# A change to a kernel

A Trainium2 kernel in Tile. Each change is traced through the code before it is run; then its result is given, and at the end why.

## The inputs

From the reference program:

~~~python
D_MODEL = 1024
BATCH = 1
SEQ = 2048
DEPTH = 1
D_MIX = 2 * D_MODEL
M_WIDTH = D_MIX // 2
M_HEADS = 4
M_HD = M_WIDTH // M_HEADS
M_CHUNK = 64
CONV_K = 4
A_WIDTH = D_MIX - M_WIDTH
A_HEADS = 8
A_VHD = A_WIDTH // A_HEADS
A_QKD = A_VHD // 2
Q_BLOCK = 128
N_BUCKETS = 32
MAX_DIST = 128
EPS = 1e-6
SPLIT_SIZES = (M_WIDTH, M_WIDTH, M_WIDTH, M_WIDTH, M_WIDTH, M_HEADS, M_HEADS,
               A_WIDTH, A_WIDTH, A_WIDTH, A_WIDTH)
D_IN = 5 * M_WIDTH + 2 * M_HEADS + 4 * A_WIDTH
kernel_name = "hymba_mlstm_diffattn_hybrid"
_drawn_inputs = setup_inputs
def setup_inputs(seed: int = 0) -> dict:
    key = jax.random.key(seed)
    ks = jax.random.split(key, 20)
    f32 = jnp.float32
    nrm = lambda k, s: jax.random.normal(k, s, f32)
    return {
        "x": nrm(ks[0], (BATCH, SEQ, D_MODEL)),
        "c": nrm(ks[1], (BATCH, D_MODEL)),
        "norm_w": 1.0 + 0.02 * nrm(ks[2], (DEPTH, D_MODEL)),
        "w_ada": 0.3 * D_MODEL ** -0.5 * nrm(ks[3], (DEPTH, D_MODEL, 3 * D_MODEL)),
        "b_ada": 0.01 * nrm(ks[4], (DEPTH, 3 * D_MODEL)),
        "w_in": D_MODEL ** -0.5 * nrm(ks[5], (DEPTH, D_MODEL, D_IN)),
        "b_i": 0.1 * nrm(ks[6], (DEPTH, M_HEADS)),
        "b_f": jnp.linspace(3.0, 6.0, M_HEADS, dtype=f32)[None, :] + 0.1 * nrm(ks[7], (DEPTH, M_HEADS)),
        "conv_q_w": CONV_K ** -0.5 * nrm(ks[8], (DEPTH, CONV_K, M_WIDTH)),
        "conv_k_w": CONV_K ** -0.5 * nrm(ks[9], (DEPTH, CONV_K, M_WIDTH)),
        "m_norm_w": 1.0 + 0.02 * nrm(ks[10], (DEPTH, M_WIDTH)),
        "lambda_q1": 0.1 * nrm(ks[11], (DEPTH, A_QKD)),
        "lambda_k1": 0.1 * nrm(ks[12], (DEPTH, A_QKD)),
        "lambda_q2": 0.1 * nrm(ks[13], (DEPTH, A_QKD)),
        "lambda_k2": 0.1 * nrm(ks[14], (DEPTH, A_QKD)),
        "a_norm_w": 1.0 + 0.02 * nrm(ks[15], (DEPTH, A_VHD)),
        "rel_bias": 0.5 * nrm(ks[16], (N_BUCKETS, A_HEADS)),
        "w_out": D_MIX ** -0.5 * nrm(ks[17], (DEPTH, D_MIX, D_MODEL)),
        "final_norm_w": 1.0 + 0.02 * nrm(ks[18], (D_MODEL,)),
    }
def setup_inputs(seed=0):
    import zlib
    import numpy as np
    out = dict(_drawn_inputs(seed))
    spreads = {}
    factors = {'norm_w': 8.0,
     'b_ada': 8.0,
     'b_i': 200.0,
     'b_f': 2.739,
     'conv_q_w': 4.28,
     'conv_k_w': 4.174,
     'm_norm_w': 150.683,
     'lambda_q1': 6.966,
     'lambda_k1': 8.0,
     'lambda_q2': 8.0,
     'lambda_k2': 8.0,
     'a_norm_w': 120.134,
     'rel_bias': 5.043,
     'final_norm_w': 25.344}
    for name, (base, spread) in spreads.items():
        noise = np.random.default_rng([zlib.crc32(name.encode()), seed]).standard_normal(out[name].shape)
        drawn = base * np.exp(spread * noise) if base else spread * noise
        out[name] = __import__('jax').numpy.asarray(drawn.astype(out[name].dtype))
    for name, factor in factors.items():
        out[name] = (out[name] * factor).astype(out[name].dtype)
    return out
~~~

## The kernel

This version passes the check below. Parts that the changes do not touch are left out, as marked.

~~~python
import heapq
import numpy as np
import concourse.bass as bass
import concourse.tile as tile
from concourse import mybir
F32 = mybir.dt.float32
F32R = mybir.dt.float32r
AF = mybir.ActivationFunctionType
ALU = mybir.AluOpType
AX = mybir.AxisListType
PSUM = bass.MemoryType.PSUM
DRAM = bass.MemoryType.DRAM
P = 128
S = 2048
D = 1024
NT = S // P
KT = D // P
MH = 4
MD = 256
AH = 8
EPS = 1e-6
BIG = 1e30
C_MQ, C_MK, C_MV, C_MO, C_MZ, C_MI = 0, 1024, 2048, 3072, 4096, 5120
C_AQ = 5128
C_AK, C_AV, C_AZ = C_AQ + 1024, C_AQ + 2048, C_AQ + 3072
def bucket_table():
# ... lines 27 to 30 left out
    b = np.where(n < 16, n, large)
    t = np.zeros((33, 384), np.float32)
    for xx in range(383):
        nn = 255 - xx
        if nn >= 0:
            t[b[nn], xx] = 1.0
        else:
            t[32, xx] = 1.0
    t[32, 383] = 1.0
    return t
NR = 36864
NF = 14888
ATT = 16384
W0 = 28672
MST = 8192
SML = 10272
RAW = 11296
TMP = 13344
def shaped(a, shape):
    if len(shape) == 2:
        return a.rearrange("p (a b) -> p a b", a=shape[0])
    if len(shape) == 3:
        return a.rearrange("p (a b c) -> p a b c", a=shape[0], b=shape[1])
    return a
class Lane:
    def __init__(self, prog, name):
        self.prog, self.name = prog, name
    def __getattr__(self, method):
        def note(*args, **kwargs):
            self.prog.note(self.name, method, args, kwargs)
        return note
class Program:
    LANES = ("tensor", "vector", "scalar", "gpsimd", "sync")
    CELL = {"SB": 32, "PSUM": 512, "DRAM": 512}
    SELF = {"tensor": 0.0, "vector": 130.0, "scalar": 150.0, "gpsimd": 130.0, "sync": 0.0}
    CROSS = {"tensor": 420.0, "vector": 180.0, "scalar": 200.0, "gpsimd": 180.0, "sync": 100.0}
    def __init__(self):
        self.ops = []
        self.wrote, self.read = {}, {}
        self.hold = None
        for n in self.LANES:
            setattr(self, n, Lane(self, n))
# ... lines 73 to 100 left out
    def width(ap):
        n = 1
        for d in ap.shape[1:]:
            n *= d
        return n
# ... lines 106 to 156 left out
        ops = self.ops
# ... lines 158 to 203 left out
    def issue(self, nc):
        for k in self.order():
            lane, method, args, kwargs = self.ops[k][:4]
            getattr(getattr(nc, lane), method)(*args, **kwargs)
class K:
    def __init__(self, tc, ins, out):
        self.tc = tc
        self.nc = Program()
        self.i = ins
        self.out = out
    def r(self, off, shape):
        return shaped(self.ar[:, off:off + int(np.prod(shape))], shape)
    def f(self, off, shape, dt=F32, parts=P):
        a = self.af[0:parts, off:off + int(np.prod(shape))]
        return shaped(a if dt is F32 else a.bitcast(dt), shape)
    def split(self, hi, lo, src, scale=1.0, lo_eng=None):
        nc = self.nc
        nc.scalar.activation(hi, src, AF.Copy, scale=scale)
        hf = hi.bitcast(F32)
        if scale == 1.0:
            (lo_eng or nc.vector).tensor_tensor(lo, src, hf, op=ALU.subtract)
        else:
            nc.vector.scalar_tensor_tensor(lo, src, scale, hf, op0=ALU.mult, op1=ALU.subtract)
    def build(self):
        tc, nc = self.tc, self.nc
        with tc.tile_pool(name="cst", bufs=1) as cst, \
             tc.tile_pool(name="ps", bufs=1, space=PSUM) as ps, \
             tc.tile_pool(name="dr", bufs=1, space=DRAM) as dr, \
# ... lines 232 to 234 left out
            self.ar = cst.tile([P, NR], F32R, name="ar")
            self.af = cst.tile([P, NF], F32, name="af")
            self.banks()
            self.constants()
            self.columns()
            self.load_x(0)
            for g in range(4):
                self.adaln(g)
                at = len(nc.ops) - 1
                self.make_h(0, (2 * g, 2 * g + 1))
            nc.hold = at
            self.load_x(1)
            self.make_h(1)
            self.spill_h(0)
            self.spill_h(1)
            self.phase_a(0)
            self.gate_rows(0)
            self.late_constants()
            self.bias_tiles()
            self.out_gate()
            self.load_x(2)
            self.load_x(3)
            self.make_h(2)
            self.make_h(3)
            self.spill_h(2)
            self.spill_h(3)
            self.attention(0)
            self.phase_a(1)
            self.gate_rows(1)
            self.gates()
            self.attention(1)
            self.phase_m(0)
            self.phase_m(1)
            self.mlstm()
            self.out_proj()
            nc.issue(tc.nc)
    def scratch(self):
        dr = self.dr
        def d(name, shape):
            return dr.tile(shape, F32, name=name)
        self.dQ = [d(f"dQ{h}", [2, P, S]) for h in range(AH)]
# ... lines 276 to 282 left out
        self.dG = [d(f"dG{t}", [P, 8, 512]) for t in range(4)]
        self.dH = [d(f"dH{t}", [2, P, KT, 512]) for t in range(4)]
        self.dC = [d(f"dC{t}", [P, 8, 512]) for t in range(4)]
        self.dB = d("dB", [P, D])
        self.dT = [d(f"dT{h}", [P * 513]) for h in range(AH)]
        self.dM = d("dM", [64, P])
    def banks(self):
        ps = self.ps
        self.ring = {
            "S": [ps.tile([P, 1024], F32, name=f"ps_S{j}") for j in range(2)],
            "tr": [ps.tile([P, 512], F32, name="ps_tr")],
            "pv": [ps.tile([P, 512], F32, name="ps_pv")],
            "pj": [ps.tile([P, 512], F32, name=f"ps_pj{j}") for j in range(2)],
        }
        self.ring["mm"] = [t[:, j * 512:(j + 1) * 512] for t in self.ring["S"] for j in range(2)]
        self.ring["hh"] = self.ring["mm"] + self.ring["tr"] + self.ring["pv"]
        self.turn = {t: 0 for t in self.ring}
    def psum(self, tag, name=None):
        r = self.ring[tag]
        self.turn[tag] += 1
        return r[self.turn[tag] % len(r)]
    def constants(self):
        nc, cst = self.nc, self.cst
        from concourse.masks import make_identity
        self.ident = cst.tile([P, P], F32, name="ident")
        make_identity(self.tc.nc, self.ident)
        self.ones = cst.tile([P, P], F32, name="ones")
        nc.gpsimd.memset(self.ones, 1.0)
        self.half = cst.tile([P, 8], F32, name="half")
        nc.gpsimd.memset(self.half, -0.5)
        self.tri = cst.tile([P, P], F32, name="tri")
        nc.gpsimd.affine_select(self.tri, self.ones, pattern=[[1, P]], compare_op=ALU.is_ge,
                                fill=0.0, base=0, channel_multiplier=-1)
        self.hst = cst.tile([P, 3, NT], F32, name="hst")
        self.halo = cst.tile([P, 16, 3], F32, name="halo")
        nc.gpsimd.memset(self.halo, 0.0)
    def late_constants(self):
        nc, cst = self.nc, self.cst
        cw = self.cols[:, 104:168]
        nc.vector.tensor_scalar(cw[:, 0:32], cw[:, 0:32], 1.0 / 64.0, None, op0=ALU.mult)
        self.cw = cw.rearrange("p (j k c) -> p j k c", j=2, k=4)
        self.mnw = self.cols[:, 96:104]
        nc.vector.tensor_scalar(self.mnw, self.mnw, 0.25, None, op0=ALU.mult)
        self.anw = self.cols[:, 168:169]
        nc.vector.tensor_scalar(self.anw, self.anw, 0.4, None, op0=ALU.mult)
        self.bif = cst.tile([P, 8], F32, name="bif")
        nc.sync.dma_start(out=self.bif[:, 0:4], in_=self.i["b_i"][0:1, :].to_broadcast([P, 4]))
        nc.sync.dma_start(out=self.bif[:, 4:8], in_=self.i["b_f"][0:1, :].to_broadcast([P, 4]))
        lq = self.f(MST, [4, 64])
        for j, nm in enumerate(("lambda_q1", "lambda_k1", "lambda_q2", "lambda_k2")):
            nc.sync.dma_start(out=lq[:, j, :], in_=self.i[nm][0:1, :].to_broadcast([P, 64]))
        lt = self.f(MST + 256, [2, 64])
        ls = cst.tile([P, 2], F32, name="ls")
        self.nlam = cst.tile([P, 1], F32, name="nlam")
        for j in range(2):
            nc.vector.tensor_tensor(lt[:, j, :], lq[:, 2 * j, :], lq[:, 2 * j + 1, :], op=ALU.mult)
        nc.vector.tensor_reduce(ls, lt, axis=AX.X, op=ALU.add)
        nc.scalar.activation(ls, ls, AF.Exp)
        nc.vector.tensor_tensor(self.nlam, ls[:, 1:2], ls[:, 0:1], op=ALU.subtract)
        nc.vector.tensor_scalar(self.nlam, self.nlam, -0.2, None, op0=ALU.add)
    def rsqrt(self, dst, src, scale, n, tmp):
        nc = self.nc
        nc.vector.tensor_scalar(tmp, src, scale, EPS, op0=ALU.mult, op1=ALU.add)
        nc.gpsimd.tensor_tensor(dst, tmp, self.half[:, :n], op=ALU.pow)
    def ht(self, slot, lo):
        return self.r(slot * 8192 + lo * 4096, [KT, 512])
    def wring(self, lo):
        return self.r(W0 + lo * 3072, [KT, 3 * P])
    def columns(self):
        nc, cst = self.nc, self.cst
        self.cols = cst.tile([P, 169], F32, name="cols")
        i = self.i
        sets = (((0, i["c"][0]), (32, i["b_ada"][0, 0:2048]), (64, i["norm_w"][0]), (96, i["m_norm_w"][0])),
                ((0, i["conv_q_w"][0].rearrange("k c -> (k c)")), (32, i["conv_k_w"][0].rearrange("k c -> (k c)")),
                 (64, i["a_norm_w"][0])))
        for n, (vecs, parts) in enumerate(zip(sets, (104, 65))):
            rows = self.f(RAW + n * P, [P], parts=parts)
            if n == 0:
                nc.gpsimd.memset(rows, 0.0)
            for at, src in vecs:
                nc.sync.dma_start(out=rows[at:at + src.shape[0] // P, :], in_=src.rearrange("(k p) -> k p", p=P))
            pt = self.psum("pj")
            nc.tensor.transpose(pt[:, 0:parts], rows, self.ident[0:parts, 0:parts])
            nc.vector.tensor_copy(self.cols[:, 104 * n:104 * n + parts], pt[:, 0:parts])
        c8 = self.cols[:, 0:8]
        th = cst.tile([P, KT], F32, name="cth")
        nc.scalar.activation(th, c8, AF.Tanh, scale=0.5)
        self.sc = cst.tile([P, KT], F32, name="sc")
        nc.vector.scalar_tensor_tensor(self.sc, th, 1.0, c8, op0=ALU.add, op1=ALU.mult)
        nc.vector.tensor_scalar(self.sc, self.sc, 0.5, None, op0=ALU.mult)
        self.shift = cst.tile([P, KT], F32, name="shift")
        self.gsc = cst.tile([P, KT], F32, name="gsc")
    def adaln(self, g):
        nc = self.nc
        acc = self.f(SML + 512 * (g % 2), [2, 256])
        for s in range(2):
            slab = self.f((0, 2048, MST)[(2 * g + s) % 3], [4, 2, 256])
            rows = self.i["w_ada"][0, s * 512:(s + 1) * 512, :]
            for q in range(2):
# ... lines 382 to 384 left out
            for j in range(4):
                k = 4 * s + j
                if k == 0:
                    nc.vector.tensor_scalar(acc, slab[:, j], self.sc[:, 0:1], None, op0=ALU.mult)
                else:
                    nc.vector.scalar_tensor_tensor(acc, slab[:, j], self.sc[:, k:k + 1], acc,
                                                   op0=ALU.mult, op1=ALU.add)
        pm = self.psum("pj")
        ks = slice(2 * g, 2 * g + 2)
        for q, dst in ((1, self.gsc), (0, self.shift)):
            for j in range(2):
                nc.tensor.matmul(pm[:, 2 * q + j:2 * q + j + 1], acc[:, q, j * P:(j + 1) * P], self.ones[:, 0:1],
                                 start=True, stop=True)
            nc.vector.tensor_tensor(dst[:, ks], pm[:, 2 * q:2 * q + 2],
                                    self.cols[:, 32 + 8 * q + 2 * g:34 + 8 * q + 2 * g], op=ALU.add)
        nc.vector.scalar_tensor_tensor(self.gsc[:, ks], self.gsc[:, ks], 1.0,
                                       self.cols[:, 64 + 2 * g:66 + 2 * g], op0=ALU.add, op1=ALU.mult)
    def load_x(self, tg):
        nc = self.nc
        x = self.i["x"][0]
        junk = self.f(TMP, [1024]) if tg else self.ring["S"][0]
        ss, tmp, rr = (self.hst[:, q, 4 * tg:4 * tg + 4] for q in range(3))
        for j in range(4):
            t = tg * 4 + j
            xt = self.f(4096 * (1 - tg % 2) + 1024 * j, [1024])
            nc.sync.dma_start(out=xt, in_=x[t * P:(t + 1) * P, :])
            nc.scalar.activation(junk, xt, AF.Square, accum_out=ss[:, j:j + 1])
            self.rsqrt(rr[:, j:j + 1], ss[:, j:j + 1], 1.0 / D, 1, tmp[:, j:j + 1])
            nc.vector.tensor_scalar(xt, xt, rr[:, j:j + 1], None, op0=ALU.mult)
    def make_h(self, tg, ks=range(KT)):
        nc = self.nc
        ybuf = [self.f((TMP if tg == 0 else MST) + 512 * j, [512]) for j in range(3)]
        xt = [self.f(4096 * (1 - tg % 2) + 1024 * j, [1024]) for j in range(4)]
        for k in ks:
            pt = self.psum("hh" if tg == 0 else "pj")
            for j in range(4):
                nc.tensor.transpose(pt[:, j * P:(j + 1) * P], xt[j][:, k * P:(k + 1) * P], self.ident)
            y = ybuf[k % 3]
            nc.scalar.activation(y, pt, AF.Identity, bias=self.shift[:, k:k + 1], scale=self.gsc[:, k:k + 1])
            hi = self.ht(tg % 2, 0)[:, k, :]
            if tg == 0:
                nc.scalar.activation(hi, y, AF.Copy)
            else:
                nc.vector.tensor_copy(hi, y)
            eng = nc.vector if k % 2 and tg else nc.gpsimd
            eng.tensor_tensor(self.ht(tg % 2, 1)[:, k, :], y, hi.bitcast(F32), op=ALU.subtract)
    def spill_h(self, tg):
        for lo in range(2):
            self.nc.sync.dma_start(out=self.dH[tg][lo], in_=self.ht(tg % 2, lo).bitcast(F32))
    def load_h(self, half):
        for tg in (2 * half, 2 * half + 1):
            for lo in range(2):
                self.nc.sync.dma_start(out=self.ht(tg % 2, lo).bitcast(F32), in_=self.dH[tg][lo])
    def out_gate(self):
        nc = self.nc
        ga, gb = self.f(4096, [1024]), self.f(5120, [1024])
        for k in range(KT):
            slab = self.f(6144 + 1024 * (k % 2), [1024])
            nc.sync.dma_start(out=slab, in_=self.i["w_ada"][0, k * P:(k + 1) * P, 2048:3072])
            if k == 0:
                nc.vector.tensor_scalar(ga, slab, self.sc[:, 0:1], None, op0=ALU.mult)
            else:
                nc.vector.scalar_tensor_tensor(ga, slab, self.sc[:, k:k + 1], ga, op0=ALU.mult, op1=ALU.add)
        nc.sync.dma_start(out=gb, in_=self.i["b_ada"][0:1, 2048:3072].to_broadcast([P, 1024]))
        for n in range(2):
            pg = self.psum("pv")
            cs = slice(n * 512, (n + 1) * 512)
            nc.tensor.matmul(pg, self.ones, ga[:, cs], start=True, stop=True)
            nc.vector.tensor_tensor(gb[:, cs], pg, gb[:, cs], op=ALU.add)
        nc.sync.dma_start(out=self.dB, in_=gb)
    def gate_rows(self, half):
        nc, cst = self.nc, self.cst
        G = self.r(34816, [KT, 16])
        if half == 0:
            gw = self.f(TMP + 1024, [KT, 8])
            nc.sync.dma_start(out=gw, in_=self.i["w_in"][0, :, C_MI:C_MI + 8].rearrange("(k p) c -> p k c", p=P))
            nc.vector.tensor_copy(G[:, :, 0:8], gw)
            nc.vector.tensor_tensor(G[:, :, 8:16], gw, G[:, :, 0:8].bitcast(F32), op=ALU.subtract)
            self.pre = cst.tile([P, NT, 8], F32, name="pre")
        gr = self.f(TMP, [1024], parts=16)
        for tg in range(2):
            pg = self.psum("tr")
            n = 0
            for k in range(KT):
                for lo in range(2):
                    nc.tensor.matmul(pg[0:16, :], G[:, k, :], self.ht(tg, lo)[:, k, :],
                                     start=(n == 0), stop=(n == 15))
                    n += 1
            nc.vector.tensor_copy(gr[:, tg * 512:(tg + 1) * 512], pg[0:16, :])
        pt = self.psum("tr")
        ptv = pt[:, 0:128].rearrange("p (c g) -> p c g", g=16)
        for c in range(8):
            nc.tensor.transpose(ptv[:, c, :], gr[:, c * P:(c + 1) * P], self.ident[0:16, 0:16])
        pre = self.pre[:, 8 * half:8 * half + 8, :]
        nc.vector.tensor_copy(pre, ptv[:, :, 8:16])
        nc.vector.tensor_tensor(pre, ptv[:, :, 0:8], pre, op=ALU.add)
    def gates(self):
        nc, cst = self.nc, self.cst
        ao = TMP
        def tmp_(n, parts=P):
            nonlocal ao
            a = self.f(ao, [n], parts=parts)
            ao += n
            return a
        pre = self.pre
        nc.vector.tensor_tensor(pre, pre, self.bif.unsqueeze(1).to_broadcast([P, NT, 8]), op=ALU.add)
        def t64(name):
            return cst.tile([P, 64], F32, name=name)
# ... lines 493 to 520 left out
        bl = cst.tile([64, 1], F32, name="bl")
# ... lines 522 to 534 left out
        nc.vector.tensor_tensor(rows[:, 3, :], rows[:, 0, :], rows[:, 2, :], op=ALU.max)
        p2 = self.psum("tr", "ps_r2")
        nc.tensor.transpose(p2[0:64, 0:1], rows[:, 2, :], self.ident[0:1, 0:1])
        mp = cst.tile([64, 1], F32, name="mp")
        nc.vector.tensor_copy(mp, p2[0:64, 0:1])
        nc.vector.tensor_scalar(cm, cm, mp, None, op0=ALU.max)
        nc.sync.dma_start(out=self.dM, in_=cm)
        p3 = self.psum("pv", "ps_r3")
        nc.tensor.transpose(p3[:, 0:64], cm, self.ident[0:64, 0:64])
        nc.tensor.matmul(p3[:, 64:192], self.ones[0:1, :], rows[:, 2:4, :], start=True, stop=True)
        mall = tmp_(192)
        nc.vector.tensor_copy(mall, p3[:, 0:192])
        self.g_u = u
        self.g_iw, self.g_fl, self.g_ws, self.g_dc = (t64(f"ge{j}") for j in range(4))
        M, mprev, ML = mall[:, 0:64], mall[:, 64:128], mall[:, 128:192]
        nc.vector.tensor_tensor(self.g_iw, mprev, M, op=ALU.subtract)
        nc.vector.tensor_tensor(self.g_fl, b, M, op=ALU.add)
        nc.vector.tensor_tensor(self.g_ws, u, ML, op=ALU.subtract)
        nc.vector.tensor_tensor(self.g_dc, mprev, ML, op=ALU.subtract)
        nc.scalar.activation(self.g_iw, self.g_iw, AF.Exp)
        nc.scalar.activation(self.g_fl, self.g_fl, AF.Exp, scale=-1.0)
        nc.scalar.activation(self.g_ws, self.g_ws, AF.Exp)
        nc.scalar.activation(self.g_dc, self.g_dc, AF.Exp)
    def load_w(self, c0, slot, ncol=P):
        nc = self.nc
        w = self.i["w_in"][0]
        for j in range(ncol // P):
            raw = self.f(RAW + (self.nw % 2) * 1024, [KT, P])
            self.nw += 1
            cs = slice((slot + j) * P, (slot + j + 1) * P)
            hi, lo = self.wring(0)[:, :, cs], self.wring(1)[:, :, cs]
            hold, nc.hold = nc.hold, (nc.hold if self.nw > 2 else None)
            nc.sync.dma_start(out=raw, in_=w[:, c0 + j * P:c0 + (j + 1) * P].rearrange("(k p) c -> p k c", p=P))
            nc.hold = hold
            nc.scalar.activation(hi, raw, AF.Copy)
            nc.gpsimd.tensor_tensor(lo, raw, hi.bitcast(F32), op=ALU.subtract)
        cs = slice(slot * P, slot * P + ncol)
        return self.wring(0)[:, :, cs], self.wring(1)[:, :, cs]
    def proj_c(self, w, slot, name):
        nc = self.nc
        hi, lo = w
        pj = self.psum("pj", name)
        h0, h1 = self.ht(slot, 0), self.ht(slot, 1)
        for k in range(KT):
            nc.tensor.matmul(pj, hi[:, k, :], h0[:, k, :], start=(k == 0), stop=False)
            nc.tensor.matmul(pj, hi[:, k, :], h1[:, k, :], start=False, stop=False)
            nc.tensor.matmul(pj, lo[:, k, :], h0[:, k, :], start=False, stop=(k == KT - 1))
        return pj
    def proj_t(self, w, slot, j2, name):
        nc = self.nc
        hi, lo = w
        pj = self.psum("pj", name)
        h0, h1 = self.ht(slot, 0), self.ht(slot, 1)
        for j in range(2):
            ts = slice((2 * j2 + j) * P, (2 * j2 + j + 1) * P)
            o = pj[:, j * 256:(j + 1) * 256]
            for k in range(KT):
                nc.tensor.matmul(o, h0[:, k, ts], hi[:, k, :], start=(k == 0), stop=False)
                nc.tensor.matmul(o, h0[:, k, ts], lo[:, k, :], start=False, stop=False)
                nc.tensor.matmul(o, h1[:, k, ts], hi[:, k, :], start=False, stop=(k == KT - 1))
        return pj
    def phase_a(self, half):
        nc = self.nc
        if half == 0:
            self.nw, self.wa, self.wc = 0, 0, 2
        tgs = (2 * half, 2 * half + 1)
        st = 0
        def stage():
            nonlocal st
            st += 1
            o = MST + (st % 2) * 1024
            return self.f(o, [512], F32R), self.f(o + 512, [512], F32R)
        def head_qk(c0, slot, dst, scale, nm):
            w = self.load_w(c0, slot)
            for tg in tgs:
                pj = self.proj_c(w, tg % 2, f"ps_a{nm}_{tg}")
                hi, lo = stage()
                self.split(hi, lo, pj, scale)
                ts = slice(tg * 512, (tg + 1) * 512)
                nc.sync.dma_start(out=dst[0][:, ts], in_=hi.bitcast(F32))
                nc.sync.dma_start(out=dst[1][:, ts], in_=lo.bitcast(F32))
        def head_z(h, slot):
            w = self.load_w(C_AZ + P * h, slot)
            for tg in tgs:
                pj = self.proj_c(w, tg % 2, f"ps_az{h}_{tg}")
                hi, lo = stage()
                th, zg = hi.bitcast(F32), lo.bitcast(F32)
                nc.scalar.activation(th, pj, AF.Tanh, scale=0.5)
                nc.vector.scalar_tensor_tensor(zg, th, 1.0, pj, op0=ALU.add, op1=ALU.mult)
                nc.sync.dma_start(out=self.dZ[h][:, tg * 512:(tg + 1) * 512], in_=zg)
        a, c = self.wa, self.wc
        for pr in range(AH // 2):
            h0 = 2 * pr
            head_qk(C_AQ + P * h0, c, self.dQ[h0], -0.125, f"q{h0}")
            head_qk(C_AQ + P * (h0 + 1), a, self.dQ[h0 + 1], -0.125, f"q{h0 + 1}")
            head_qk(C_AK + P * h0, 1, self.dK[h0], 1.0, f"k{h0}")
            head_qk(C_AK + P * (h0 + 1), c, self.dK[h0 + 1], 1.0, f"k{h0 + 1}")
            w = self.load_w(C_AV + 256 * pr, min(a, 1), 256)
            for tg in tgs:
                for j2 in range(2):
                    pj = self.proj_t(w, tg % 2, j2, f"ps_av{pr}_{tg}_{j2}")
                    hi, lo = stage()
                    self.split(hi, lo, pj)
                    t0 = tg * 512 + j2 * 256
                    for s, buf in ((0, hi), (1, lo)):
                        bv = buf.bitcast(F32).rearrange("p (j h e) -> p j h e", j=2, h=2)
                        for hh in range(2):
                            nc.sync.dma_start(
                                out=self.dV[h0 + hh][s][t0:t0 + 256, :].rearrange("(j p) e -> p j e", p=P),
                                in_=bv[:, :, hh, :])
            head_z(h0, c)
            head_z(h0 + 1, 1)
            a, c = c, a
        self.wa, self.wc = a, c
    def bias_tiles(self):
        nc, cst = self.nc, self.cst
        rb = cst.tile([33, AH], F32, name="rb")
        nc.gpsimd.memset(rb, BIG)
        rl = cst.tile([32, AH], F32, name="rl")
        nc.sync.dma_start(out=rb[0:32, :], in_=self.i["rel_bias"])
        nc.sync.dma_start(out=rl, in_=self.i["rel_bias"][31:32, :].to_broadcast([32, AH]))
        nc.vector.tensor_tensor(rb[0:32, :], rl, rb[0:32, :], op=ALU.subtract)
        tb = self.f(SML, [384], parts=33)
        nc.sync.dma_start(out=tb, in_=self.i["bucket_table"])
        lh = self.f(SML + 384, [P], parts=33)
        sb = self.f(SML + 512, [384])
        for h in range(AH):
            nc.vector.tensor_scalar(lh, self.ones[0:33, :], rb[:, h:h + 1], None, op0=ALU.mult)
            pb = self.psum("tr", f"ps_T{h}")
            nc.tensor.matmul(pb[:, 0:384], lh, tb, start=True, stop=True)
            nc.vector.tensor_copy(sb, pb[:, 0:384])
            dst = self.dT[h].rearrange("(p c) -> p c", c=513)[:, 0:384]
            nc.sync.dma_start(out=dst, in_=sb)
    def attention(self, half):
        nc, cst = self.nc, self.cst
        ke_ = S // 2 * (half + 1)
        Kt = self.r(ATT, [2, S])
        Vt = self.r(ATT + 4096, [2, NT, P])
        qbuf = [self.r(ATT + 8192 + 1024 * j, [2, 2, 256]) for j in range(2)]
        wbuf = [(self.r(o, [512]), self.r(o + 512, [512]))
                for o in (ATT + 10240, ATT + 11264, 34944, 35968)[:3]]
        en = ke_
        ebuf = [self.f(en * j, [en]) for j in range(4)]
        T = self.f(SML, [256])
        zt = self.f(SML + 256, [256])
        sqb = self.f(SML + 512, [256])
        dgb = sqb
        c_ = self.f(SML + 768, [256])
        NS = 4
        if half == 0:
            self.nwb = 0
            self.at_small = (
                [cst.tile([P, 4], F32, name=f"mn{j}") for j in range(NS)],
                [cst.tile([P, 1], F32, name=f"nm{j}") for j in range(NS)],
                [cst.tile([P, 2, 2], F32, name=f"Z{j}") for j in range(NS)],
                [cst.tile([P, 2], F32, name=f"rZ{j}") for j in range(NS)],
                [cst.tile([P, 6], F32, name=f"ss{j}") for j in range(2)])
        mnt, nmt, Zt, rt, sst = self.at_small
        ne = 0
        nm_i = 0
        for h in range(AH):
            for m in range(2):
                for s in range(2):
                    nc.sync.dma_start(out=Kt[s * 64:(s + 1) * 64, m, 0:ke_].bitcast(F32),
                                      in_=self.dK[h][s][m * 64:(m + 1) * 64, 0:ke_])
            for s in range(2):
                nc.sync.dma_start(out=Vt[:, s, 0:ke_ // P].bitcast(F32),
                                  in_=self.dV[h][s][0:ke_, :].rearrange("(t p) e -> p t e", p=P))
            nc.sync.dma_start(out=T, in_=self.dT[h][127:127 + P * 512].rearrange("(p c) -> p c", c=512)[:, 0:256])
            for pi in range(4 * half, 4 * half + 4):
                q0 = pi * 256
                Qt = qbuf[pi % 2]
                for m in range(2):
                    for r in range(2):
# ... lines 709 to 713 left out
                for bq in range(2):
# ... lines 715 to 722 left out
                    Z = Zt[sid]
# ... lines 724 to 765 left out
                    w.append(e[0])
                pv = self.psum("pv", f"ps_o{h}_{pi}")
                o = pv[:, 0:256]
                for g in range(pi + 1):
                    last = g == pi
                    tr = self.psum("tr", f"ps_w{h}_{pi}_{g}")
                    blocks = [(2 * g, 0), (2 * g, 1)] + ([] if last else [(2 * g + 1, 0)]) + [(2 * g + 1, 1)]
                    for n, (kb, bq) in enumerate(blocks):
                        nc.tensor.transpose(tr[:, n * P:(n + 1) * P], w[bq][:, kb * P:(kb + 1) * P], self.ident)
                    nn = len(blocks) * P
                    hi, lo = wbuf[self.nwb % 3]
                    self.nwb += 1
                    nc.scalar.activation(hi[:, 0:nn], tr[:, 0:nn], AF.Copy)
                    nc.vector.tensor_tensor(lo[:, 0:nn], tr[:, 0:nn], hi[:, 0:nn].bitcast(F32), op=ALU.subtract)
                    for kk in range(2):
                        kb = 2 * g + kk
                        cs = slice(kk * 256, nn) if kk else slice(0, 256)
                        oo = o[:, 128:256] if (last and kk) else o
                        nc.tensor.matmul(oo, Vt[:, 0, kb, :], hi[:, cs], start=(g == 0 and kk == 0), stop=False)
                        nc.tensor.matmul(oo, Vt[:, 0, kb, :], lo[:, cs], start=False, stop=False)
                        nc.tensor.matmul(oo, Vt[:, 1, kb, :], hi[:, cs], start=False, stop=(last and kk == 1))
                nc.scalar.activation(sqb, o, AF.Square)
                ps = self.psum("tr", f"ps_ss{h}_{pi}")
                for bq in range(2):
                    nc.tensor.matmul(ps[:, bq:bq + 1], sqb[:, bq * P:(bq + 1) * P], self.ones[:, 0:1],
                                     start=True, stop=True)
                s6 = sst[pi % 2]
                self.rsqrt(s6[:, 2:4], ps[:, 0:2], 1.0 / P, 2, s6[:, 0:2])
                for bq in range(2):
                    nc.gpsimd.tensor_scalar(dgb[:, bq * P:(bq + 1) * P], self.ident, s6[:, 2 + bq:3 + bq], 1.0,
                                            op0=ALU.mult, op1=ALU.mult)
                nc.vector.scalar_tensor_tensor(c_, o, self.anw, zt, op0=ALU.mult, op1=ALU.mult)
                nc.tensor.matmul(pv[:, 256:512], self.ones, dgb, start=True, stop=True)
                nc.vector.tensor_tensor(c_, pv[:, 256:512], c_, op=ALU.mult)
                nc.sync.dma_start(out=self.dA[pi // 2][:, h, (pi % 2) * 256:(pi % 2 + 1) * 256], in_=c_)
    def phase_m(self, half):
        nc = self.nc
        bufs = [(self.f(MST + 1040 * j, [515]), self.f(MST + 1040 * j + 516, [512])) for j in range(2)]
        nb = 0
        def stage():
            nonlocal nb
            nb += 1
            return bufs[nb % 2]
        def conv(qk, hm, sub, slot):
            ct = 2 * hm + sub
            dst = self.dMK if qk else self.dMQ
            hl = self.halo[:, qk * 8 + ct, :]
            cw = self.cw[:, qk, :, ct:ct + 1]
            w = self.load_w((C_MK if qk else C_MQ) + P * ct, slot)
            for tg in range(2):
                pj = self.proj_c(w, tg, "")
                xin, acc = stage()
                nc.vector.tensor_copy(xin[:, 0:3], hl)
                nc.scalar.activation(xin[:, 3:515], pj, AF.Copy)
                nc.vector.tensor_copy(hl, xin[:, 512:515])
                nc.vector.tensor_scalar(acc, xin[:, 3:515], cw[:, 3], None, op0=ALU.mult)
                for j in (2, 1, 0):
                    nc.vector.scalar_tensor_tensor(acc, xin[:, j:j + 512], cw[:, j], acc,
                                                   op0=ALU.mult, op1=ALU.add)
                th = xin[:, 0:512]
                nc.scalar.activation(th, acc, AF.Tanh, scale=0.5 if qk else 32.0)
                nc.vector.scalar_tensor_tensor(acc, th, 1.0, acc, op0=ALU.add, op1=ALU.mult)
                nc.sync.dma_start(out=dst[2 * half + tg][:, ct, :], in_=acc)
        def value(hm, slot):
            w = self.load_w(C_MV + 256 * hm, slot, 256)
            for tg in range(2):
                for j2 in range(2):
                    pj = self.proj_t(w, tg, j2, "")
                    out = stage()[1]
                    nc.scalar.activation(out, pj, AF.Copy)
                    nc.sync.dma_start(
                        out=self.dMV[2 * half + tg][j2 * 256:(j2 + 1) * 256, hm, :]
                        .rearrange("(j p) e -> p j e", p=P),
                        in_=out.rearrange("p (j e) -> p j e", j=2))
# ... lines 840 to 865 left out
    def mlstm(self):
        nc, cst = self.nc, self.cst
        o = 0
        def alloc(*shape):
            nonlocal o
            a = self.f(o, list(shape))
            o += int(np.prod(shape))
            return a
# ... lines 874 to 885 left out
        sm = [cst.tile([P, 8, 4], F32, name=f"sm{j}") for j in range(2)]
        bst = cst.tile([P, 4, 6], F32, name="bst")
        mv = cst.tile([P, 4, 2], F32, name="mvt")
        for c in range(NT):
# ... lines 890 to 941 left out
            den = num[:, :, 256]
            nc.vector.tensor_scalar(s[:, 0], den, -1.0, None, op0=ALU.mult)
            nc.vector.tensor_tensor(s[:, 0], den, s[:, 0], op=ALU.max)
            nc.vector.tensor_tensor(s[:, 0], s[:, 0], self.g_fl[:, 4 * c:4 * c + 4], op=ALU.max)
# ... lines 946 to 950 left out
            for h in range(MH):
                nc.vector.tensor_scalar(hn, num[:, h, 0:256], mv[:, h, 0:1], s[:, 6, h:h + 1],
                                        op0=ALU.subtract, op1=ALU.mult)
                pH = self.psum("mm")
                for dt in range(2):
                    nc.tensor.transpose(pH[:, dt * P:(dt + 1) * P], hn[:, dt * P:(dt + 1) * P], self.ident)
                for dt in range(2):
                    j = 2 * h + dt
                    nc.vector.scalar_tensor_tensor(gT[:, j, :], pH[:, dt * P:(dt + 1) * P],
                                                   self.mnw[:, j:j + 1], gT[:, j, :], op0=ALU.mult, op1=ALU.mult)
            nc.sync.dma_start(out=self.dC[g][:, :, cs], in_=gT)
    def out_proj(self):
        nc, cst = self.nc, self.cst
        gb = self.f(6944, [1024])
        stg = [self.f(o, [1024]) for o in (SML, MST, MST + 1024)]
        cat_f = [self.f(MST, [8, P]), self.f(MST + 1024, [8, P])]
        xt = self.f(RAW, [1024])
        fnw = self.f(RAW + 1024, [1024])
        junk = self.f(SML, [1024])
        ch, cl = self.r(32768, [16, P]), self.r(34816, [16, P])
        def wo(k, lo):
            return self.r(((k + 8) % 16) * 2048 + lo * 1024, [1024])
        nc.sync.dma_start(out=gb, in_=self.dB)
        nc.sync.dma_start(out=fnw, in_=self.i["final_norm_w"].rearrange("(o d) -> o d", o=1).to_broadcast([P, 1024]))
        for k in range(16):
            raw = stg[0 if k < 6 else k % 3]
            nc.sync.dma_start(out=raw, in_=self.i["w_out"][0, k * P:(k + 1) * P, :])
            nc.vector.tensor_tensor(raw, raw, gb, op=ALU.mult)
            nc.scalar.activation(wo(k, 0), raw, AF.Copy)
            nc.vector.tensor_tensor(wo(k, 1), raw, wo(k, 0).bitcast(F32), op=ALU.subtract)
        fs = [cst.tile([P, 3], F32, name=f"fs{j}") for j in range(2)]
        for c in range(NT):
            g, cs = c // 4, slice((c % 4) * P, (c % 4 + 1) * P)
            for m, src in ((0, self.dC), (1, self.dA)):
                nc.sync.dma_start(out=cat_f[m], in_=src[g][:, :, cs])
                for q in range(2):
                    fs_, rs = slice(4 * q, 4 * q + 4), slice(8 * m + 4 * q, 8 * m + 4 * q + 4)
                    nc.scalar.activation(ch[:, rs, :], cat_f[m][:, fs_, :], AF.Copy)
                    nc.gpsimd.tensor_tensor(cl[:, rs, :], cat_f[m][:, fs_, :], ch[:, rs, :].bitcast(F32),
                                            op=ALU.subtract)
            nc.sync.dma_start(out=xt, in_=self.i["x"][0, c * P:(c + 1) * P, :])
            for n in range(2):
                ns = slice(n * 512, (n + 1) * 512)
                po = self.psum("pj")
                for k in range(16):
                    nc.tensor.matmul(po, ch[:, k, :], wo(k, 0)[:, ns], start=(k == 0), stop=False)
                    nc.tensor.matmul(po, ch[:, k, :], wo(k, 1)[:, ns], start=False, stop=False)
                    nc.tensor.matmul(po, cl[:, k, :], wo(k, 0)[:, ns], start=False, stop=(k == 15))
                nc.vector.tensor_tensor(xt[:, ns], po, xt[:, ns], op=ALU.add)
            f = fs[c % 2]
            nc.scalar.activation(junk, xt, AF.Square, accum_out=f[:, 0:1])
            self.rsqrt(f[:, 2:3], f[:, 0:1], 1.0 / D, 1, f[:, 1:2])
            nc.vector.scalar_tensor_tensor(xt, xt, f[:, 2:3], fnw, op0=ALU.mult, op1=ALU.mult)
            nc.sync.dma_start(out=self.out[c * P:(c + 1) * P, :], in_=xt)
_INS = ["x", "c", "norm_w", "w_ada", "b_ada", "w_in", "b_i", "b_f", "conv_q_w", "conv_k_w",
        "m_norm_w", "lambda_q1", "lambda_k1", "lambda_q2", "lambda_k2", "a_norm_w",
        "rel_bias", "w_out", "final_norm_w"]
def kernel(**inputs):
# ... lines 1009 to 1014 left out
    for name, a in given.items():
        arrays[f"in_{name}_dram"] = a
        aps[name] = nc.dram_tensor(f"in_{name}_dram", a.shape, mybir.dt.from_np(a.dtype),
                                   kind="ExternalInput").ap()
    out = nc.dram_tensor("out_0_dram", (S, D), F32, kind="ExternalOutput").ap()
# ... lines 1020 to 1024 left out
~~~

## The check

Each version is built for the chip and then run in the instruction-level simulator with its race detector on. The run must end, and the outputs must be finite and agree with the reference within bounds. A version can fail by a data race, a semaphore race, a deadlock, NaN or inf, wrong values, a read of memory that it has not written, or a refusal by the build. The simulator fills memory that was never written with NaN and refuses most reads of bytes that still belong to an earlier tile. Tile gives a tile its slot at its first write; tiles of one tag take their slots in the order in which the code first writes them, while other ready work may be reordered; a deadlock over slots is found when the kernel is built.

## Change 1, to the kernel above

~~~diff
--- before.py
+++ after.py
@@ -40,7 +40,9 @@
     return t
 NR = 36864
 NF = 14888
-ATT = 16384
+HT = (0, 8192, 16384, 0)
+KV = 8192
+ATT = 24576
 W0 = 28672
 MST = 8192
 SML = 10272
@@ -245,21 +247,19 @@
             nc.hold = at
             self.load_x(1)
             self.make_h(1)
-            self.spill_h(0)
-            self.spill_h(1)
-            self.phase_a(0)
-            self.gate_rows(0)
-            self.late_constants()
-            self.bias_tiles()
-            self.out_gate()
-            self.load_x(2)
-            self.load_x(3)
-            self.make_h(2)
+            nc.hold = None
+            self.hs = HT[0:2]
+            mid = iter((lambda: (self.late_constants(), self.bias_tiles(), self.spill_h(0, 0)),
+                        lambda: (self.out_gate(), self.gate_rows(0), self.spill_h(0, 1)),
+                        lambda: (self.load_x(2), self.make_h(2), self.load_x(3), self.spill_h(1, 0)),
+                        lambda: self.spill_h(1, 1)))
+            self.phase_a(0, mid)
             self.make_h(3)
-            self.spill_h(2)
-            self.spill_h(3)
+            self.hs = HT[2:4]
             self.attention(0)
             self.phase_a(1)
+            for q in range(4):
+                self.spill_h(2 + q // 2, q % 2)
             self.gate_rows(1)
             self.gates()
             self.attention(1)
@@ -345,7 +345,7 @@
         nc.vector.tensor_scalar(tmp, src, scale, EPS, op0=ALU.mult, op1=ALU.add)
         nc.gpsimd.tensor_tensor(dst, tmp, self.half[:, :n], op=ALU.pow)
     def ht(self, slot, lo):
-        return self.r(slot * 8192 + lo * 4096, [KT, 512])
+        return self.r(self.hs[slot] + lo * 4096, [KT, 512])
     def wring(self, lo):
         return self.r(W0 + lo * 3072, [KT, 3 * P])
     def columns(self):
@@ -406,31 +406,32 @@
         ss, tmp, rr = (self.hst[:, q, 4 * tg:4 * tg + 4] for q in range(3))
         for j in range(4):
             t = tg * 4 + j
-            xt = self.f(4096 * (1 - tg % 2) + 1024 * j, [1024])
+            xt = self.f((0 if tg == 1 else 4096) + 1024 * j, [1024])
             nc.sync.dma_start(out=xt, in_=x[t * P:(t + 1) * P, :])
             nc.scalar.activation(junk, xt, AF.Square, accum_out=ss[:, j:j + 1])
             self.rsqrt(rr[:, j:j + 1], ss[:, j:j + 1], 1.0 / D, 1, tmp[:, j:j + 1])
             nc.vector.tensor_scalar(xt, xt, rr[:, j:j + 1], None, op0=ALU.mult)
     def make_h(self, tg, ks=range(KT)):
         nc = self.nc
-        ybuf = [self.f((TMP if tg == 0 else MST) + 512 * j, [512]) for j in range(3)]
-        xt = [self.f(4096 * (1 - tg % 2) + 1024 * j, [1024]) for j in range(4)]
+        ybuf = [self.f((TMP if tg == 0 else 0) + 512 * j, [512]) for j in range(3)]
+        xt = [self.f((0 if tg == 1 else 4096) + 1024 * j, [1024]) for j in range(4)]
         for k in ks:
-            pt = self.psum("hh" if tg == 0 else "pj")
+            pt = self.psum("hh")
             for j in range(4):
                 nc.tensor.transpose(pt[:, j * P:(j + 1) * P], xt[j][:, k * P:(k + 1) * P], self.ident)
             y = ybuf[k % 3]
             nc.scalar.activation(y, pt, AF.Identity, bias=self.shift[:, k:k + 1], scale=self.gsc[:, k:k + 1])
-            hi = self.ht(tg % 2, 0)[:, k, :]
-            if tg == 0:
+            hi, lo = (self.r(HT[tg] + 4096 * j, [KT, 512])[:, k, :] for j in range(2))
+            if tg == 0 and k < 6:
                 nc.scalar.activation(hi, y, AF.Copy)
             else:
                 nc.vector.tensor_copy(hi, y)
-            eng = nc.vector if k % 2 and tg else nc.gpsimd
-            eng.tensor_tensor(self.ht(tg % 2, 1)[:, k, :], y, hi.bitcast(F32), op=ALU.subtract)
-    def spill_h(self, tg):
-        for lo in range(2):
-            self.nc.sync.dma_start(out=self.dH[tg][lo], in_=self.ht(tg % 2, lo).bitcast(F32))
+            eng = nc.vector if k % 2 and (tg or k > 5) else nc.gpsimd
+            eng.tensor_tensor(lo, y, hi.bitcast(F32), op=ALU.subtract)
+    def spill_h(self, tg, lo):
+        src = self.r(HT[tg] + 4096 * lo, [KT, 512]).bitcast(F32)
+        for q in range(0, KT, 2):
+            self.nc.sync.dma_start(out=self.dH[tg][lo][:, q:q + 2, :], in_=src[:, q:q + 2, :])
     def load_h(self, half):
         for tg in (2 * half, 2 * half + 1):
             for lo in range(2):
@@ -563,7 +564,7 @@
             self.nw += 1
             cs = slice((slot + j) * P, (slot + j + 1) * P)
             hi, lo = self.wring(0)[:, :, cs], self.wring(1)[:, :, cs]
-            hold, nc.hold = nc.hold, (nc.hold if self.nw > 2 else None)
+            hold, nc.hold = nc.hold, None
             nc.sync.dma_start(out=raw, in_=w[:, c0 + j * P:c0 + (j + 1) * P].rearrange("(k p) c -> p k c", p=P))
             nc.hold = hold
             nc.scalar.activation(hi, raw, AF.Copy)
@@ -593,7 +594,7 @@
                 nc.tensor.matmul(o, h0[:, k, ts], lo[:, k, :], start=False, stop=False)
                 nc.tensor.matmul(o, h1[:, k, ts], hi[:, k, :], start=False, stop=(k == KT - 1))
         return pj
-    def phase_a(self, half):
+    def phase_a(self, half, mid=iter(())):
         nc = self.nc
         if half == 0:
             self.nw, self.wa, self.wc = 0, 0, 2
@@ -645,6 +646,11 @@
             head_z(h0, c)
             head_z(h0 + 1, 1)
             a, c = c, a
+            for step in mid:
+                nc.hold = len(nc.ops) - 1
+                step()
+                nc.hold = None
+                break
         self.wa, self.wc = a, c
     def bias_tiles(self):
         nc, cst = self.nc, self.cst
@@ -668,11 +674,11 @@
     def attention(self, half):
         nc, cst = self.nc, self.cst
         ke_ = S // 2 * (half + 1)
-        Kt = self.r(ATT, [2, S])
-        Vt = self.r(ATT + 4096, [2, NT, P])
-        qbuf = [self.r(ATT + 8192 + 1024 * j, [2, 2, 256]) for j in range(2)]
+        Kt = self.r(KV, [2, S])
+        Vt = self.r(KV + 4096, [2, NT, P])
+        qbuf = [self.r(ATT + 1024 * j, [2, 2, 256]) for j in range(2)]
         wbuf = [(self.r(o, [512]), self.r(o + 512, [512]))
-                for o in (ATT + 10240, ATT + 11264, 34944, 35968)[:3]]
+                for o in (ATT + 2048, ATT + 3072, 34944)]
         en = ke_
         ebuf = [self.f(en * j, [en]) for j in range(4)]
         T = self.f(SML, [256])
@@ -969,7 +975,7 @@
         junk = self.f(SML, [1024])
         ch, cl = self.r(32768, [16, P]), self.r(34816, [16, P])
         def wo(k, lo):
-            return self.r(((k + 8) % 16) * 2048 + lo * 1024, [1024])
+            return self.r((4, 5, 6, 7, 12, 13, 0, 1, 2, 3, 8, 9, 10, 11, 14, 15)[k] * 2048 + lo * 1024, [1024])
         nc.sync.dma_start(out=gb, in_=self.dB)
         nc.sync.dma_start(out=fnw, in_=self.i["final_norm_w"].rearrange("(o d) -> o d", o=1).to_broadcast([P, 1024]))
         for k in range(16):
~~~

### Trace

1. The hunks in diff order.
- Constants: `HT = (0, 8192, 16384, 0)` and `KV = 8192` are new. `ATT` becomes 24576.
- `build`: `nc.hold` is cleared after `make_h(1)`, `self.hs` selects the h slots, four `mid` steps run inside `phase_a(0)`, and spills of 2 and 3 follow `phase_a(1)`.
- `ht`: the base comes from `self.hs`.
- `load_x` / `make_h`: x sits at `af` 0 for tg 1 and at 4096 otherwise. y sits at TMP for tg 0 and at 0 otherwise. Every group uses the "hh" banks, and the engine choices change.
- `spill_h`: one half (hi or lo) per call, in four DMAs of two k each.
- `load_w`: the hold is always None for the load.
- `phase_a`: takes `mid`, and runs one step after each pair.
- `attention`: the K and V buffers move in `ar`.
- `out_proj`: `wo` slots are permuted.

2. The `ar` map (36864 columns). An h group takes 8192. Group 0 has 0..8191, group 1 has 8192..16383, group 2 has 16384..24575, and group 3 has 0..8191. In attention, Kt is 8192..12287, Vt 12288..16383, and qbuf 24576..26623. The wbuf pairs are at 26624, 27648 and 34944, the last ending at 35967. The weight ring is 28672..34815 and G is 34816..34943. No pair that is live together overlaps, and all lie inside 36864.

3. Does `phase_a` pick the right h? For half 0, `self.hs = HT[0:2]` gives slot 0 → 0 and slot 1 → 8192. For half 1, `HT[2:4]` gives tg 2, slot 0 → 16384 and tg 3, slot 1 → 0. This matches `make_h`, which writes `self.r(HT[tg] + 4096 * j, ...)`. `self.hs` is set before the first `ht` call, because the new `make_h` no longer calls `ht`. This closes.

4. Do the `mid` steps destroy anything live? There are four pairs and four lambdas, and `break` takes one per pair. Step 1 uses MST 8192..8575, SML, and a read of group 0 for the spill. The stage buffers at MST are fully used by `head_z` before that point in program order. Step 2 uses `af` 4096..8191 for `out_gate` and TMP for `gate_rows(0)`, whose `self.ht(tg, lo)` reads groups 0 and 1 while both are intact. Step 3 loads x2 at 4096, consumes it in `make_h(2)`, then loads x3 at 4096 over it. Step 4 spills the lo part of group 1. After that, `make_h(3)` overwrites group 0, already spilled in steps 1 and 2, and attention overwrites group 1, spilled in steps 3 and 4. The default `iter(())` is empty for half 1. The program order is sound here.

5. x3 waits at 4096..8191 until `make_h(3)`. In attention(0), `ebuf` is 4 × 1024 = 0..4095, and in `phase_a` only RAW, MST and the `ar` tile are written. x3 is not disturbed.

6. Now `make_h` group by group, with its y buffers against its x buffers.
- tg 0: xt is 4096..8191, y is TMP + 512j = 13344..14879. Disjoint.
- tg 2 and tg 3: xt is 4096..8191, y is 0..1535. Disjoint.
- tg 1: `xt = [self.f((0 if tg == 1 else 4096) + 1024 * j, [1024])` gives 0, 1024, 2048, 3072. `ybuf = [self.f((TMP if tg == 0 else 0) + 512 * j, [512])` gives 0..511, 512..1023, 1024..1535.
Do these overlap while x is still needed?

7. The trips of `make_h(1)` by hand.
- k=0: the transposes read columns 0..127 of each xt. The activation then writes y to `ybuf[0]`, `af` 0..511, which is `xt[0][:, 0:512]`.
- k=1: the transpose for j=0 reads `xt[0][:, 128:256]`, `af` 128..255. These bytes now hold y of k=0. Then y goes to 512..1023, the rest of `xt[0]`.
- k=2: j=0 reads `af` 256..383, again y of k=0. y then goes to 1024..1535, the first half of `xt[1]`.
- k=3: j=1 reads `af` 1408..1535, y of k=2.
- k=7: j=0 reads `af` 896..1023, written as `ybuf[1]`, while j=1 reads 1920..2047, which stays intact.
So token block 4 (rows 512..639) is wrong for k=1..7 and block 5 (rows 640..767) for k=3.

8. Could a reordering save it? The write of y at k=0 precedes the k=1 read in the order the code notes it, over the same bytes of one tile `af`. Tile records that as a read after write and orders it. The body of `Program.order` is left out. Nothing printed gives these reads another copy of x, since `load_x(1)` writes x only to 0..4095. The ordering makes the wrong read deterministic, with neither a race nor a stale-tile refusal: both names are slices of `af`.

9. Are the corrupted values finite? y is gsc·x̂ + shift of normalised data, already written when read, and of ordinary size. Its transpose is affined again with the scale of another channel. No NaN arises there. The printed softmax and gate code works with subtracted maxima, and the tail normalises with EPS.

10. Size of the error: h of 128 tokens is wrong in 7 of 8 channel groups. It feeds q, k, v and z of attention(0) directly, and through `spill_h(1, ...)` the saved h of group 1 as well. Those output rows change by the order of the branch outputs themselves, far from rounding.

11. Remaining places. `wo` uses 4..7, 12, 13, 0..3, 8..11, 14, 15: a permutation of 0..15, ending at 32767 below `ch` at 32768. "hh" hands out single 2 KiB banks, so each 512-column output fits one bank, as the Trainium skill's PSUM page asks. The GpSimd subtraction reads only SBUF operands y and hi. `spill_h` pieces are k pairs over all 8 k. The hold mechanism in `note` and `order` is left out and is not judged.

12. Weighing: the layout of h, K and V and the interleaved steps close. The y buffers of `make_h(1)` lie on top of its own x tiles, with no printed line separating them. The forecast is a run that ends with finite outputs that disagree with the reference, on every schedule that honours the noted order.

Verdict before the run: it gives wrong values (chance of passing: 3 in 100).

### Result

The version produced NaN or inf.

~~~text
NonfiniteError: dt.float32@ge1_186_set:[[64, 128], [1, 64]]_acted has 31 nonfinite elements, 0.37841796875%
~~~

## Trying a fix

Steps 6 and 7 found the fault. `ge1` is `g_fl` in `gates`, 128 by 64 values; 31 of 8192 is 0.378%. `gate_rows(0)` reads the spoilt group 1, so `b + M` likely falls too low for the `Exp` with `scale=-1.0`, which overflows. Group 1 needs y outside 0..4095.

~~~diff
--- before.py
+++ after.py
@@ -414,5 +414,5 @@
     def make_h(self, tg, ks=range(KT)):
         nc = self.nc
-        ybuf = [self.f((TMP if tg == 0 else 0) + 512 * j, [512]) for j in range(3)]
+        ybuf = [self.f((TMP, MST, 0, 0)[tg] + 512 * j, [512]) for j in range(3)]
         xt = [self.f((0 if tg == 1 else 4096) + 1024 * j, [1024]) for j in range(4)]
         for k in ks:
~~~

Group 1 gets y at 8192..9727, its place before the change: clear of x at 0..4095, below SML at 10272, and not needed again until the stages of `phase_a`. The other groups keep disjoint ranges and the space total stays. Finite gates should return. The risk left is a second fault in left-out code, such as `order`, `phase_m` or `mlstm`, that depends on the moved `ar` slots; the printed map shows none. Chance of passing: 88 in 100.

The patched version passed the check.

The run confirms that moving group 1's y to 8192..9727 ends the message and brings the outputs within bounds; the patched version was not run on a chip. It cures the fault and adds no ordering edge by hand. It gives up the change's move of group 1's y to 0. That oversized gate inputs made `b + M` low remains likely, as the try says; no run printed that sum, and lines of `gates` between its first sums and the printed tail, where `b` and `u` are formed, are left out. The code shows no other group with y over its own x.

## Why change 1 failed

A write to a buffer that lies over x must come, in program order, after the last read of the bytes of x that it covers; the rule comes from the code, since both are slices of `af`. Before the change, group 1's y sat at MST, 8192..9727, and its x at 0..4095, so every k read unspoilt x. A chip would compute the same wrong h, since the order is program order; the trouble is not one of checking only (not run).

The trace in hindsight. Steps 6 to 8 found the overwrite correctly. Step 9 went wrong: "The printed softmax and gate code works with subtracted maxima". That holds for `g_iw`, `g_ws` and `g_dc`, each of which subtracts `M` or `ML`, but not for `nc.vector.tensor_tensor(self.g_fl, b, M, op=ALU.add)` followed by `AF.Exp, scale=-1.0`. Its exponent is `-(b + M)`: `M` enters it, but not as a maximum over the values being exponentiated, so no printed line bounds it from above. It also called the corrupted values "of ordinary size" without multiplying by the printed `'norm_w': 8.0`, which enters `gsc` and is applied two or three times.

Step 10 followed h to attention and the spill and left out `gate_rows(0)`, whose `self.ht(tg, lo)` reads group 1. Tracing that to the exponential of `g_fl` would have made NaN or inf a leading forecast, although the exact magnitudes needed estimates. Step 12's forecast of finite outputs rests on step 9 and falls with it. The patched version, which moves only the y buffers of group 1, bears out the location. The address counts of steps 2, 6 and 7 hold when recounted.

To carry over. When a move of scratch buffers makes a normalised input pass through its scale again, multiply out the drawn scale factors and follow the result into every exponential. Check for each one whether its argument is really bounded above, by a subtracted maximum or otherwise, before calling the error finite.
